# A change to a kernel

A Trainium2 kernel in Tile. Each change is traced through the code before it is run; then its result is given, and at the end why.

## The inputs

From the reference program:

~~~python
D_MODEL = 2048
BATCH = 1
SEQ = 512
DEPTH = 1
N_MIXERS = 4
N_SWA = (DEPTH + 3) // N_MIXERS
N_RWKV = (DEPTH + 2) // N_MIXERS
N_MLSTM = (DEPTH + 1) // N_MIXERS
N_FOX = DEPTH // N_MIXERS
SWA_HEAD_DIM = 64
SWA_HEADS = D_MODEL // SWA_HEAD_DIM
SWA_KV_HEADS = SWA_HEADS // 8
SWA_GROUP = SWA_HEADS // SWA_KV_HEADS
SWA_WIDTH = SWA_HEADS * SWA_HEAD_DIM
SWA_KV_WIDTH = SWA_KV_HEADS * SWA_HEAD_DIM
SWA_IN = 2 * SWA_WIDTH + 2 * SWA_KV_WIDTH
SWA_WINDOW = 128
SWA_BLOCK = 128
REL_BUCKETS = 32
REL_MAX_DIST = 128
RWKV_HEAD_DIM = 64
RWKV_HEADS = D_MODEL // RWKV_HEAD_DIM
RWKV_DECAY_LORA = 96
RWKV_AAA_LORA = 96
RWKV_N_MIX = 6
MLSTM_HEADS = 8
MLSTM_V_DIM = D_MODEL // MLSTM_HEADS
MLSTM_QK_DIM = MLSTM_V_DIM // 2
MLSTM_QK_WIDTH = MLSTM_HEADS * MLSTM_QK_DIM
MLSTM_V_WIDTH = MLSTM_HEADS * MLSTM_V_DIM
MLSTM_IN = 2 * MLSTM_QK_WIDTH + 3 * MLSTM_V_WIDTH + 2 * MLSTM_HEADS
MLSTM_CHUNK = 128
FOX_HEAD_DIM = 64
FOX_HEADS = D_MODEL // FOX_HEAD_DIM
FOX_BLOCK = 128
def setup_inputs(seed=0):
    out = dict(first_inputs(seed))
    for name, value in second_inputs(seed + 1).items():
        if name != "x":
            out[name + "_2"] = value
    return out
def setup_inputs(seed=0):
    import zlib
    import numpy as np
    out = dict(_drawn_inputs(seed))
    spreads = {}
    factors = {'swa_norm': 4.766,
     'swa_q_gain': 8.0,
     'swa_k_gain': 8.0,
     'swa_sinks': 8.0,
     'attn_norm_w_2': 4.489,
     'diff_subln_w_2': 7.967,
     'mla_q_norm_w_2': 8.0,
     'mla_kv_norm_w_2': 8.0,
     'final_norm_w_2': 2.865}
    for name, (base, spread) in spreads.items():
        noise = np.random.default_rng([zlib.crc32(name.encode()), seed]).standard_normal(out[name].shape)
        drawn = base * np.exp(spread * noise) if base else spread * noise
        out[name] = __import__('jax').numpy.asarray(drawn.astype(out[name].dtype))
    for name, factor in factors.items():
        out[name] = (out[name] * factor).astype(out[name].dtype)
    return out
~~~

## The kernel

This version passes the check below. Parts that the changes do not touch are left out, as marked.

~~~python
from contextlib import ExitStack
import math
import concourse.bass as bass
import concourse.tile as tile
from concourse import mybir
from concourse._compat import with_exitstack
from concourse.masks import make_identity
F32 = mybir.dt.float32
F32R = mybir.dt.float32r
ACTF = mybir.ActivationFunctionType
ALU = mybir.AluOpType
AX = mybir.AxisListType
PSUM = bass.MemoryType.PSUM
DRAM = bass.MemoryType.DRAM
D = 2048
KT = 16
S = 512
NTB = 4
# ... lines 19 to 29 left out
def mixer_kernel(ctx, tc, x, rel_bias, swa_norm, w_in1, q_gain, k_gain, sinks, w_out1,
# ... lines 31 to 68 left out
    def pj():
        return ps_pj.tile([128, 512], F32, tag="pj", name="pj")
# ... lines 71 to 80 left out
    ot1_d = dram.tile([KT, 128, S], F32, name="ot1_d")
    ot2_d = dram.tile([KT, 128, S], F32, name="ot2_d")
# ... lines 83 to 100 left out
    class Weights:
# ... lines 102 to 136 left out
        def high(self, u):
            while self.nu < len(self.units) and self.nu <= u:
                r, o, n = self.units[self.nu]
                while self.nr < len(self.raws) and self.nr <= r + RAWB - 2:
                    self.load(self.nr)
                    self.nr += 1
                h = self.pool.tile([128, 512], F32R, tag="wh", name="wh", bufs=self.wb)
                nc.scalar.activation(out=h[:, :n], in_=self.raw_t[r][:, o:o + n], func=ACTF.Copy)
                self.hl[self.nu] = [h, None]
                self.nu += 1
        def low(self, u):
            while self.nl < len(self.units) and self.nl <= u:
                self.high(self.nl)
                r, o, n = self.units[self.nl]
                h = self.hl[self.nl][0]
                l = self.pool.tile([128, 512], F32R, tag="wl", name="wl", bufs=self.wb)
                nc.vector.tensor_tensor(out=l[:, :n], in0=self.raw_t[r][:, o:o + n], in1=f32(h[:, :n]),
                                        op=ALU.subtract)
                self.hl[self.nl][1] = l
                self.nl += 1
        def get(self, ch, k, kmin=None):
# ... lines 158 to 160 left out
            self.low(u)
            if self.nl < self.nu:
                self.low(min(self.nl, lim))
            else:
                self.high(min(self.nu, lim))
# ... lines 166 to 169 left out
    W = Weights()
    class Flow:
# ... lines 172 to 183 left out
        def run_posts(self):
            while self.posts:
                self.posts.pop(0)()
        def feed(self, pieces):
            self.extra.extend(pieces)
        def run_due(self):
            for d in self.later:
                if d[0] <= 0:
                    self.later.remove(d)
                    self.run_posts()
                    d[1]()
                    return
        def unit(self):
            self.run_posts()
# ... lines 198 to 206 left out
        def plan(self, need, units):
            n = 0
            for nd, fn in self.extra:
                if nd == need:
                    break
                n += 1
            self.rate = n / units
        def pump(self):
            need, fn = self.extra.pop(0)
            assert need is None or need in self.done, need
            self.run_posts()
# ... lines 218 to 222 left out
        def flush_later(self):
            while self.later:
                d = min(self.later, key=lambda d: d[0])
                self.later.remove(d)
                self.run_posts()
                d[1]()
            self.run_posts()
# ... lines 230 to 234 left out
    F = Flow()
    def split(h, l, src, scale=None, src_l=None):
        kw = {} if scale is None else {"scale": scale}
        nc.scalar.activation(out=h, in_=src, func=ACTF.Copy, **kw)
        def low():
            if scale is None:
                nc.vector.tensor_tensor(out=l, in0=src, in1=f32(h), op=ALU.subtract)
            else:
                nc.vector.scalar_tensor_tensor(
                    out=l, in0=src, scalar=scale, in1=f32(h), op0=ALU.mult, op1=ALU.subtract)
        F.post(low)
    def k_order(nk, nb):
# ... lines 247 to 251 left out
        return [(k, b, min(k_ for k_, _ in o[i:])) for i, (k, b) in enumerate(o)]
    def proj_n(ch, nk, lhs, outs, evac):
        for k, b, km in k_order(nk, len(outs)):
            wh, wl = W.get(ch, k, km)
# ... lines 256 to 262 left out
    def proj_t(ch, nk, items, keep=False):
        for k, b, km in k_order(nk, len(items)):
            cols, parts, evac = items[b]
            wh, wl = W.get(ch, k, 0 if keep else km)
# ... lines 267 to 278 left out
    c_kv = W.chunk(w_in1[:, 2048:2560], KT, 1, 512)
    c_q = [W.chunk(w_in1[:, g * 512:(g + 1) * 512], KT, 1, 512) for g in range(4)]
    c_g1 = [W.chunk(w_in1[:, 2560 + c * 512:2560 + (c + 1) * 512], KT, 1, 512) for c in range(4)]
    c_o1 = [W.chunk(w_out1[:, c * 512:(c + 1) * 512], KT, 1, 512) for c in range(4)]
    c_cq = W.chunk(w_in2[:, 4096:4608], KT, 1, 512)
    c_ck = W.chunk(w_in2[:, 4608:4928], KT, 1, 320)
    c_pe = W.chunk(uq3[:, :, 128:192], 4, 1, 512)
    c_m, c_dqk, c_dv = {}, {}, {}
    def reg_m(h):
        q = W.chunk(uq3[:, h, 0:128], 4, 4, 128)
        if h % 2 == 0:
            kv = W.chunk(w_ukv[:, h * 256:(h + 2) * 256], 2, 1, 512)
        else:
            kv = W.chunk(w_ukv[:, h * 256:h * 256 + 128], 2, 2, 128)
        c_m[h] = (q, kv)
    def reg_dqk(h):
        c_dqk[h] = W.chunk(a3[:, 0:2, h * 128:(h + 1) * 128], KT, 2, 256)
    def reg_dv(h):
        c_dv[h] = W.chunk(a3[:, 2, h * 128:(h + 1) * 128], KT, 4, 128)
    reg_dqk(0)
    reg_m(0)
    for h in range(8):
        reg_dv(h)
        if h < 7:
            reg_m(h + 1)
            reg_dqk(h + 1)
    c_g2 = [W.chunk(w_in2[:, o:o + 512], KT, 1, 512) for o in (4928, 5440, 3072, 3584)]
    wo2 = [w_out2[1024:2048], w_out2[0:1024]]
    c_o2 = [[W.chunk(w_[:, c * 512:(c + 1) * 512], 8, 1, 512) for w_ in wo2] for c in range(4)]
    identr = const.tile([128, 128], F32R, name="identr")
    ident = f32(identr)
    mhalf = const.tile([128, 8], F32, name="mhalf")
    ones2 = const.tile([128, 2], F32, name="ones2")
    gcols = const.tile([128, 39], F32, name="gcols")
    nsink = const.tile([128, 32], F32, name="nsink")
    gkq = const.tile([128, 64], F32, name="gkq")
    rb2 = const.tile([128, LK], F32, name="rb2")
    rstd1 = const.tile([128, NTB], F32, name="rstd1")
    rstd2 = const.tile([128, NTB], F32, name="rstd2")
    mrstd = const.tile([128, 1], F32, name="mrstd")
    nlam = const.tile([128, 1], F32, name="nlam")
    G1, G2, GQ, GKV, GSUB = 0, 16, 32, 36, 38
    xa = P("xa", side="left")
    xh1 = xa.tile([128, KT, S], F32R, tag="h", name="xh1")
    xl1 = xa.tile([128, KT, S], F32R, tag="l", name="xl1")
    bvec = rb2[:32, :384]
    xs = P("xs", side="right")
    def load_x(c, parts=1):
        t = xs.tile([128, NTB, 512], F32, tag="x", name="xcol", bufs=3)
        n = 512 // parts
        for i in range(parts):
            o = c * 512 + i * n
            nc.sync.dma_start(out=t[:, :, i * n:(i + 1) * n],
                              in_=x[:, o:o + n].rearrange("(t p) c -> p t c", p=128))
        return t
    grow = xs.tile([39, 128], F32, name="grow")
    def load_g(r, ap):
        n = ap.shape[1] // 128
        nc.sync.dma_start(out=grow[r:r + n, :], in_=ap[0].rearrange("(k p) -> k p", p=128))
    load_g(0, swa_norm)
    xc = [xs.tile([128, NTB, 512], F32, tag="x", name="xcol", bufs=3)]
    for i, (a, b) in enumerate(((0, 128), (128, 256), (256, 512))):
        nc.sync.dma_start(out=xc[0][:, :, a:b], in_=x[:, a:b].rearrange("(t p) c -> p t c", p=128))
        if i % 2 == 0:
            W.load(i // 2)
    W.nr = 2
    warm = xs.tile([128, 1], F32, name="warm")
    nc.gpsimd.memset(warm, 0.0)
    nc.scalar.activation(out=warm, in_=warm, func=ACTF.Exp)
    eye = xs.tile([128, 128], F32, name="eye")
    make_identity(nc, eye)
    nc.vector.memset(mhalf, -0.5)
    nc.vector.memset(ones2, 1.0)
    nc.vector.tensor_copy(out=identr, in_=eye)
    warm_ps = pj().rearrange("p (a b) -> p a b", b=128)
    def warm_up(n):
        for i in range(n):
            nc.tensor.transpose(warm_ps[:, i % 4, :], ident, ident)
    warm_up(14)
    gps = tpt()
    nc.tensor.transpose(gps[:, 0, :16], grow[:16], ident[:16, :16])
    nc.vector.tensor_copy(out=gcols[:, 0:16], in_=gps[:, 0, :16])
    ss1 = xs.tile([128, NTB, 4], F32, name="ss1")
    def squares(xcol, c, ss, pool, t):
        junk = pool.tile([128, 512], F32, tag="junk", name="junk", bufs=1)
        nc.scalar.activation(out=junk, in_=xcol[:, t, :], func=ACTF.Square,
                             accum_out=ss[:, t, c:c + 1])
    def x_to_t(xcol, c, i, xh, xl, off, gbase, alt=False):
        k = 4 * c + i
        tp = ps_sc.tile([128, 4, 128], F32, tag="sc", name="xtp") if alt else tpt()
        for t in range(NTB):
            nc.tensor.transpose(tp[:, t, :], xcol[:, t, i * 128:(i + 1) * 128], ident)
        split(xh[:, k, off:off + S], xl[:, k, off:off + S],
              tp.rearrange("p t c -> p (t c)"), gcols[:, gbase + k:gbase + k + 1])
    def row_bcast(dst, col, n=128):
        o = ps_sc.tile([128, 512], F32, tag="sc", name="rbps")
        nc.tensor.matmul(o[:, :n], lhsT=col[:n].to_broadcast([n, 128]), rhs=ident[:n, :n],
                         start=True, stop=True)
        nc.scalar.activation(out=dst, in_=o[:, :n], func=ACTF.Copy)
    kv_ps = [pj() for _ in range(NTB)]
    bd = bm_d[0:1, 0:1]
    def misc_a():
        for r, ap in ((16, attn_norm), (32, qnorm), (36, kvnorm), (38, subln)):
            load_g(r, ap)
        srow = xs.tile([128, 32], F32, name="srow")
        nc.sync.dma_start(out=srow, in_=sinks[0].partition_broadcast(128))
        gq_t = xs.tile([128, 64], F32, name="gq_t")
        gk_t = xs.tile([128, 64], F32, name="gk_t")
        nc.sync.dma_start(out=gq_t, in_=q_gain[0].partition_broadcast(128))
        nc.sync.dma_start(out=gk_t, in_=k_gain[0].partition_broadcast(128))
        relt = xs.tile([32, 32], F32, name="relt")
        hot = xs.tile([32, 384], F32, name="hot")
        outm = xs.tile([32, 384], F32, name="outm")
        nc.sync.dma_start(out=relt, in_=rel_bias)
        nc.sync.dma_start(out=hot, in_=c_hot)
        nc.sync.dma_start(out=outm, in_=c_out)
        lrow = xs.tile([128, 256], F32, name="lrow")
        nc.sync.dma_start(out=lrow, in_=dlam[0].rearrange("a b -> (a b)").partition_broadcast(128))
        return srow, gq_t, gk_t, relt, hot, outm, lrow
    def spread(g):
        nc.sync.dma_start(
            out=bass.AP(tensor=bd.tensor, offset=bd.offset + g * 8 * 128 * 385,
                        ap=[[128 * 385, 8], [385, 128], [1, 383]]),
            in_=bvec[8 * g:8 * g + 8, 0:383].unsqueeze(1).to_broadcast([8, 128, 383]))
    def misc_c():
        gps = tpt()
        nc.tensor.transpose(gps[:, 0, :39], grow, ident[:39, :39])
        nc.vector.tensor_copy(out=gcols[:, 16:39], in_=gps[:, 0, 16:39])
    def misc_b(srow, gq_t, gk_t, relt, hot, outm, lrow):
        nc.vector.tensor_scalar(out=nsink, in0=srow, scalar1=-1.0, scalar2=None, op0=ALU.mult)
        nc.vector.scalar_tensor_tensor(out=gkq, in0=gq_t, scalar=-0.125, in1=gk_t,
                                       op0=ALU.mult, op1=ALU.mult)
        bps = ps_sc.tile([128, 512], F32, tag="sc", name="bps")
        nc.tensor.matmul(bps[:32, :384], lhsT=relt, rhs=hot, start=True, stop=True)
        nc.vector.scalar_tensor_tensor(out=bvec, in0=bps[:32, :384], scalar=-1.0, in1=outm,
                                       op0=ALU.mult, op1=ALU.add)
        spread(0)
        ljunk = xs.tile([128, 64], F32, name="ljunk")
        ldot = xs.tile([128, 2], F32, name="ldot")
        for i in range(2):
            nc.vector.tensor_tensor(out=ljunk, in0=lrow[:, i * 128:i * 128 + 64],
                                    in1=lrow[:, i * 128 + 64:i * 128 + 128], op=ALU.mult)
            nc.vector.tensor_reduce(out=ldot[:, i:i + 1], in_=ljunk, axis=AX.X, op=ALU.add)
        nc.scalar.activation(out=ldot, in_=ldot, func=ACTF.Exp)
        nc.vector.tensor_tensor(out=nlam, in0=ldot[:, 1:2], in1=ldot[:, 0:1], op=ALU.subtract)
        nc.vector.tensor_scalar(out=nlam, in0=nlam, scalar1=-LAM0, scalar2=None, op0=ALU.add)
    sq_done = set()
# ... lines 426 to 433 stand in the diff
            mi = misc_a()
        if k == 10:
# ... lines 436 to 447 stand in the diff
                    squares(xc[q // 4], q // 4, ss1, xs, q % 4)
        if k == 13:
            ssr = xs.tile([128, NTB], F32, name="ssr")
            nc.vector.tensor_reduce(out=ssr, in_=ss1, axis=AX.X, op=ALU.add)
            rsqrt_mean(rstd1, ssr, D)
        F.run_posts()
        for b in range(NTB):
            ah = xh1[:, k, b * 128:(b + 1) * 128]
            al = xl1[:, k, b * 128:(b + 1) * 128]
# ... lines 457 to 462 stand in the diff
    phase({ACT})
    p1 = P("p1", side="right")
    kth = p1.tile([128, 4, S], F32R, name="kth")
    ktl = p1.tile([128, 4, S], F32R, name="ktl")
    vt = [p1.tile([128, 4, 2, 64], F32R, name=f"v{t}") for t in range(NTB)]
    def hstat():
        return p1.tile([128, 8], F32, tag="st", name="st", bufs=4)
    def qn_t():
        return p1.tile([128, 512], F32, tag="qn", name="qn", bufs=4)
    def qs_t():
        return p1.tile([128, 8, 2, 64], F32R, tag="qs", name="qs", bufs=4)
    kn_all = p1.tile([128, 4, 256], F32, tag="p", name="kn_all", bufs=2)
    for t in range(NTB):
        ps = kv_ps[t]
        nc.scalar.activation(out=kn_all[:, t, :], in_=ps[:, 0:256], func=ACTF.Copy, scale=rstd1[:, t:t + 1])
        split(vt[t][:, :, 0, :], vt[t][:, :, 1, :], ps[:, 256:512].rearrange("p (g d) -> p g d", g=4),
              rstd1[:, t:t + 1])
    def k_norm(t):
        kn = kn_all[:, t, :]
        kn3 = kn.rearrange("p (g d) -> p g d", g=4)
        sq = qn_t()
        nc.scalar.activation(out=sq[:, :256], in_=kn, func=ACTF.Square)
        st = hstat()
        nc.vector.tensor_reduce(out=st[:, :4], in_=sq[:, :256].rearrange("p (g d) -> p g d", g=4),
                                axis=AX.X, op=ALU.add)
        rsqrt_mean(st[:, :4], st[:, :4], 64)
        nc.vector.tensor_tensor(out=kn3, in0=kn3, in1=gkq.unsqueeze(1).to_broadcast([128, 4, 64]),
                                op=ALU.mult)
        nc.vector.tensor_tensor(out=kn3, in0=kn3,
                                in1=st[:, :4].unsqueeze(2).to_broadcast([128, 4, 64]), op=ALU.mult)
        kd = qs_t()
        ks = kd.rearrange("p (e g) d c -> p e g d c", e=2)
        for d in range(2):
            nc.scalar.activation(out=ks[:, 0, :, d, :], in_=kn3, func=ACTF.Copy)
        for d in range(2):
            nc.vector.tensor_tensor(out=ks[:, 1, :, d, :], in0=kn3, in1=f32(ks[:, 0, :, d, :]),
                                    op=ALU.subtract)
        def tr(e, dst):
            tp = tpt()
            for g in range(4):
                nc.tensor.transpose(tp[:, g, :].bitcast(F32R),
                                    ks[:, e, g].rearrange("p a b -> p (a b)"), identr)
            if e == 0:
                nc.scalar.activation(out=dst[:, :, t * 128:(t + 1) * 128], in_=tp, func=ACTF.Copy)
            else:
                nc.vector.tensor_copy(out=dst[:, :, t * 128:(t + 1) * 128], in_=tp)
        F.defer(6, lambda: tr(0, kth))
        F.defer(7, lambda: tr(1, ktl))
        if t + 1 < NTB:
            F.defer(8, lambda: k_norm(t + 1))
    F.defer(4, lambda: k_norm(0))
    qts = {}
    biases = {}
    def swa_bias(g):
        for i in range(2):
            b = p1.tile([128, 4, 256], F32, tag="bias", name="bias", bufs=4)
            h0 = 8 * g + 4 * i
            nc.sync.dma_start(
                out=b,
                in_=bass.AP(tensor=bd.tensor, offset=bd.offset + h0 * 128 * 385 + 127,
                            ap=[[384, 128], [128 * 385, 4], [1, 256]]))
            biases[g, i] = b
    def swa_q(g):
        ps = [pj() for _ in range(NTB)]
# ... lines 527 to 559 left out
        proj_n(c_q[g], KT, lambda k, b: (xh1[:, k, b * 128:(b + 1) * 128],
                                         xl1[:, k, b * 128:(b + 1) * 128]), ps, evac)
    def swa_pieces():
# ... lines 563 to 611 left out
        def s2(n, kb):
# ... lines 613 to 617 left out
            for b in range(4):
                nc.tensor.transpose(tp[:, b, :], st[n]["p"][:, b, kb * 128:(kb + 1) * 128], ident)
# ... lines 620 to 633 left out
            ot = p1.tile([128, 2, 128], F32, tag="ot", name="ot", bufs=2)
            o4 = o.rearrange("p (k a c) -> p k a c", k=2, a=2)
            t4 = tmp.rearrange("p (k a) c -> p k a c", a=2)
            def fin():
                for a in range(2):
                    nc.vector.tensor_tensor(out=ot[64 * a:64 * a + 64], in0=o4[0:64, :, a, :],
                                            in1=t4[:, :, a, :], op=ALU.add)
                kt0 = h0 // 2
                F.defer(2, lambda: nc.sync.dma_start(
                    out=ot1_d[kt0:kt0 + 2, :, t * 128:(t + 1) * 128].rearrange("k p c -> p k c"), in_=ot))
            F.post(fin)
            del st[n]
        out_p = []
        N = len(items)
        for n in range(N + 2):
            cur = n < N
            need = ("q", items[n][0], items[n][1]) if cur else None
            prev = 1 <= n <= N
            def first(n=n, cur=cur, prev=prev):
                if cur:
                    s1(n, 0)
                if prev:
                    norm(n - 1)
            out_p.append((need, first))
            if n >= 2:
                out_p.append((None, lambda n=n: s3(n - 2)))
            if cur:
                out_p.append((None, lambda n=n: s1(n, 1)))
            if prev:
                out_p.append((None, lambda n=n: s2(n - 1, 0)))
            if prev and items[n - 1][1] > 0:
                out_p.append((None, lambda n=n: s2(n - 1, 1)))
        return out_p
    swa_bias(0)
    F.feed(swa_pieces())
    F.rate = 0.6
    for g in range(4):
        if g < 3:
            F.defer(36, lambda g=g: spread(g + 1))
        swa_q(g)
    def gate_evac(ps, rb, o, c, h, l, pool, wait):
        gs = pool.tile([128, 512], F32, tag="gs", name="gs", bufs=4)
        th = pool.tile([128, 512], F32, tag="th", name="th", bufs=4)
        nc.vector.tensor_tensor(out=gs, in0=ps, in1=rb, op=ALU.mult)
        nc.scalar.activation(out=th, in_=gs, func=ACTF.Tanh, scale=0.5)
        def rest():
            nc.vector.scalar_tensor_tensor(out=gs, in0=th, scalar=1.0, in1=gs, op0=ALU.add, op1=ALU.mult)
            nc.vector.scalar_tensor_tensor(out=gs, in0=o, scalar=c, in1=gs, op0=ALU.mult, op1=ALU.mult)
            split(h, l, gs)
        F.defer(wait, rest)
    og = {}
    def gate1(c):
        ps = [pj() for _ in range(4)]
        def load():
            og["o"] = og["gp"].tile([128, 4, S], F32, tag="oin", name="oin", bufs=2)
            nc.sync.dma_start(out=og["o"], in_=ot1_d[4 * c:4 * c + 4].rearrange("k p c -> p k c"))
        def evac(m):
            if c == 0 and m == 0:
                F.flush()
                P.close("p1")
                og["p"] = P("og1", side="right")
                og["h"] = og["p"].tile([128, KT, S], F32R, name="ogh1")
                og["l"] = og["p"].tile([128, KT, S], F32R, name="ogl1")
                og["gp"] = P("gp1", side="right")
                load()
            k = 4 * c + m
            gate_evac(ps[m], rb2[:, :S], og["o"][:, m, :], 0.5, og["h"][:, k, :], og["l"][:, k, :], og["gp"],
                      7 if c == 0 else 4)
        if c:
            F.defer(20, load)
        proj_t(c_g1[c], KT, [(slice(m * 128, (m + 1) * 128),
                              [(ps[m], lambda k: (xh1[:, k, :], xl1[:, k, :]))],
                              lambda m=m: evac(m)) for m in range(4)])
    for t in range(NTB):
        F.defer(12 + t, lambda t=t: row_bcast(rb2[:, t * 128:(t + 1) * 128], rstd1[:, t:t + 1]))
    F.rate = 1.1
    phase({ACT})
    for c in range(4):
        gate1(c)
    P.close("xa")
    xb = P("xb", side="left")
    xh2 = xb.tile([128, KT, LK], F32R, tag="h", name="xh2")
    xl2 = xb.tile([128, KT, LK], F32R, tag="l", name="xl2")
    XR = {}
    def open_xr():
        F.flush_later()
        P.close("gp1")
        XR["p"] = P("xr", side="right")
        XR["ss"] = XR["p"].tile([128, NTB, 4], F32, name="ss2")
        XR[0] = load_r(0)
        meta_in()
    def load_r(c):
        xr = XR["p"].tile([128, NTB, 512], F32, tag="xr", name="xr", bufs=2)
        nc.sync.dma_start(out=xr, in_=x[:, c * 512:(c + 1) * 512].rearrange("(t p) c -> p t c", p=128))
        return xr
    def meta_in():
        xr_p = XR["p"]
        mt = xr_p.tile([16, D], F32, name="mt")
        nc.sync.dma_start(out=mt, in_=meta)
        mss = xr_p.tile([16, 1], F32, name="mss")
        mjunk = xr_p.tile([16, D], F32, name="mjunk")
        def rest():
            nc.scalar.activation(out=mjunk, in_=mt, func=ACTF.Square, accum_out=mss)
            rsqrt_mean(mrstd[:16], mss, D, rows=16)
            mps = ps_tp.tile([128, KT, 16], F32, tag="tp", name="mps")
            for k in range(KT):
                nc.tensor.transpose(mps[:, k, :], mt[:, k * 128:(k + 1) * 128], ident[:16, :16])
            mg = xr_p.tile([128, KT, 16], F32, name="mg")
            nc.vector.tensor_tensor(
                out=mg, in0=mps, in1=gcols[:, G2:G2 + 16].unsqueeze(2).to_broadcast([128, KT, 16]),
                op=ALU.mult)
            split(xh2[:, :, 0:16], xl2[:, :, 0:16], mg)
            row_bcast(rb2[:, 0:16], mrstd, 16)
        F.defer(20, rest)
    def out1(c):
        if c:
            XR[c] = load_r(c)
        ps = [pj() for _ in range(NTB)]
        def evac(t):
            xr_p, ss2, xr = XR["p"], XR["ss"], XR[c]
            nc.vector.tensor_tensor(out=xr[:, t, :], in0=ps[t], in1=xr[:, t, :], op=ALU.add)
            squares(xr, c, ss2, xr_p, t)
            if t == NTB - 1:
                for i in range(4):
                    F.defer(4 + 2 * i, lambda i=i: x_to_t(xr, c, i, xh2, xl2, META, G2))
                if c == 3:
                    F.defer(13, finish)
                F.defer(14, lambda: nc.sync.dma_start(
                    out=x1_d[:, c * 512:(c + 1) * 512].rearrange("(t p) c -> p t c", p=128), in_=xr))
        def finish():
            ssr2 = XR["p"].tile([128, NTB], F32, name="ssr2")
            nc.vector.tensor_reduce(out=ssr2, in_=XR["ss"], axis=AX.X, op=ALU.add)
            rsqrt_mean(rstd2, ssr2, D)
            F.defer(6, lambda: [row_bcast(rb2[:, 16 + t * 128:16 + (t + 1) * 128], rstd2[:, t:t + 1])
                                for t in range(NTB)])
        proj_n(c_o1[c], KT, lambda k, b: (og["h"][:, k, b * 128:(b + 1) * 128],
# ... lines 770 to 776 left out
    def tok(k, b):
        c = slice(META + b * 128, META + (b + 1) * 128)
# ... lines 779 to 813 left out
    cq_ps = [pj() for _ in range(NTB)]
    def cq_evac(t):
# ... lines 816 to 828 left out
        if t == NTB - 1:
            for k in range(4):
                def tr(k=k):
                    tp = tpt()
                    for t_ in range(NTB):
                        nc.tensor.transpose(tp[:, t_, :], cqn[:, t_, k * 128:(k + 1) * 128], ident)
# ... lines 835 to 837 left out
    proj_n(c_cq, KT, tok, cq_ps, cq_evac)
    ck_ps = [pj() for _ in range(NTB)]
# ... lines 840 to 876 left out
    def ck_tr(k):
# ... lines 878 to 880 left out
        for t in range(NTB):
            nc.tensor.transpose(tp[:, t, :], ckn[:, t, k * 128:(k + 1) * 128], ident)
        c = slice(k * LK + META, (k + 1) * LK)
        split(B2["ckh"][:, c], B2["ckl"][:, c], tp.rearrange("p a b -> p (a b)"), g)
        tp = ps_sc.tile([128, 512], F32, tag="sc", name="cktp")
        nc.tensor.transpose(tp[:, :16], ckn[:16, 4, k * 128:(k + 1) * 128], ident[:16, :16])
        c = slice(k * LK, k * LK + META)
# ... lines 888 to 904 left out
    proj_n(c_ck, KT, tok_m, [p_[:, :320] for p_ in ck_ps + [ck_m]], ck_evac)
    pe_ps = [pj() for _ in range(NTB)]
# ... lines 907 to 947 left out
    def halves(src):
        return [lambda k: src(k, slice(0, HALF)), lambda k: src(k, slice(HALF, LK))]
    def xk(k, c):
        return xh2[:, k, c], xl2[:, k, c]
    def ckx(k, c):
        c = slice(k * LK + c.start, k * LK + c.stop)
        return B2["ckh"][:, c], B2["ckl"][:, c]
    heads = {}
    def mla_proj(h):
# ... lines 957 to 964 left out
        pq = pj()
        proj_t(cq_, 4, [(slice(0, 128), [(pq, lambda k: (B2["cqh"][:, k, :], B2["cql"][:, k, :]))],
                         lambda: split(qh, ql, pq))])
        pk = [pj(), pj()]
        hv = halves(ckx)
        def kev():
            for i in range(2):
                c = slice(i * HALF, (i + 1) * HALF)
                split(kh[:, c], kl[:, c], pk[i][:, :HALF], -1.0)
        proj_t(ckv, 2, [(slice(0, 128), [(pk[i][:, :HALF], hv[i]) for i in range(2)], kev)], keep=h % 2 == 0)
        if h % 2 == 0:
# ... lines 976 to 980 left out
            for b0 in (0, 2, 4):
                pv = pj()
                nb = min(2, 5 - b0)
                for b in range(b0, b0 + nb):
                    o = pv[:, (b - b0) * 256:(b - b0 + 1) * 256].rearrange("p (a c) -> p a c", a=2)
                    for k in range(2):
                        wh, wl = W.get(ckv, k, 0)
                        wh = wh.rearrange("p (a c) -> p a c", a=2)[:, :, 128:]
                        wl = wl.rearrange("p (a c) -> p a c", a=2)[:, :, 128:]
                        if b < 4:
                            ah, al = ckx(k, slice(b * 128, (b + 1) * 128))
                        else:
                            c = slice(2 * LK + 64 * k, 2 * LK + 64 * k + 64)
# ... lines 994 to 1005 left out
    def diff_qk(h):
        half = [slice(0, 64), slice(64, 128)]
        pq = pj()
        pk = [pj(), pj()]
# ... lines 1010 to 1025 left out
        def kev():
            ks = heads["d", h][2]
            t = wide()
            for i in range(2):
                c = slice(i * HALF, (i + 1) * HALF)
# ... lines 1031 to 1033 left out
        proj_t(c_dqk[h], KT, [
            (slice(0, 128), [(pq, lambda k: xk(k, slice(META, LK)))], qev),
            (slice(128, 256), [(pk[i][:, :HALF], hv[i]) for i in range(2)], kev)])
    def diff_v(h):
        p2 = B2["p2"]
        pk = [pj(), pj()]
        hv = halves(xk)
        def ev():
            t = wide()
            for i in range(2):
                c = slice(i * HALF, (i + 1) * HALF)
# ... lines 1045 to 1050 left out
            def tr():
                tp = tpt()
                for b in range(4):
                    nc.tensor.transpose(tp[:, b, :], t[:, b * 128:(b + 1) * 128], ident)
                split(vh[:, 0:4].rearrange("p a b -> p (a b)"), vl[:, 0:4].rearrange("p a b -> p (a b)"),
                      tp.rearrange("p a b -> p (a b)"))
            def tr2():
                tp = tpt()
                nc.tensor.transpose(tp[:64, 0, :], te, ident)
# ... lines 1060 to 1066 left out
        proj_t(c_dv[h], KT, [(slice(0, 128), [(pk[i][:, :HALF], hv[i]) for i in range(2)], ev)])
# ... lines 1068 to 1071 left out
    def attn_pieces():
# ... lines 1073 to 1075 left out
        def s1(n, comp):
# ... lines 1077 to 1084 left out
            qs = slice(j * 128, (j + 1) * 128)
# ... lines 1086 to 1089 left out
            for pi, (a, b) in enumerate(parts):
                sc = ps_sc.tile([128, 512], F32, tag="sc", name="sc2")
                o = sc[:, :b - a]
                if diff:
                    r = slice(64 * comp, 64 * comp + 64)
# ... lines 1095 to 1125 left out
        def s2(n):
# ... lines 1127 to 1136 left out
            if j == 0:
                z = slice(col(3, 256), col(3, 384))
# ... lines 1139 to 1142 left out
            for kb in range(j + 1):
                nc.tensor.transpose(tp[:, kb, :], p[:, kb * 128:(kb + 1) * 128], ident)
# ... lines 1145 to 1150 left out
        def s2b(n):
# ... lines 1152 to 1161 left out
            nc.tensor.transpose(tp[:64, 0, :], pe, ident)
            split(hd["pbh"], hd["pbl"], tp[:64, 0, :].rearrange("p (j c) -> p j c", j=4)[:, :, 16:32])
        def s3(kind, h, part):
# ... lines 1165 to 1170 left out
            for kb in ((0, 1), (2, 3))[part]:
                q0 = min(kb, 2) * 128
                c = slice(col(kb, q0), col(kb, S))
                mm(o[:, q0:], vh[:, kb, :], pth[:, c], kb == 0, False)
                mm(o[:, q0:], vh[:, kb, :], ptl[:, c], False, False)
                mm(o[:, q0:], vl[:, kb, :], pth[:, c], False, False)
            if part == 0:
                return
            oc = o.rearrange("p (j c) -> p j c", j=4)[:, :, 112:128]
            mm(oc, vh[:64, 4, :], pbh, False, False)
            mm(oc, vh[:64, 4, :], pbl, False, False)
            mm(oc, vl[:64, 4, :], pbh, False, True)
            F.done.add(("s3", kind, h))
            ot = wide()[:, :S]
            nc.scalar.activation(out=ot, in_=o, func=ACTF.Copy)
            if kind == "d":
                sq = B2["p2"].tile([128, LK], F32, tag="p", name="sq2", bufs=4)
                nc.scalar.activation(out=sq[:, :S], in_=ot, func=ACTF.Square)
                hd["sq"] = sq
            F.defer(3, lambda: nc.sync.dma_start(out=ot2_d[h + (8 if kind == "m" else 0)], in_=ot))
        def s4(h):
            sq = st["d", h]["sq"]
            sp = ps_sc.tile([128, 512], F32, tag="sc", name="sqs")
            for j in range(4):
                nc.tensor.matmul(sp[:, 2 * j:2 * j + 2], lhsT=sq[:, j * 128:(j + 1) * 128], rhs=ones2,
                                 start=True, stop=True)
            def fin():
                ssq = small("ssq", bufs=2)
                nc.vector.tensor_copy(out=ssq, in_=sp[:, 0:8].rearrange("p (a b) -> p a b", b=2)[:, :, 0])
                rsqrt_mean(B2["rsub"][:, 4 * h:4 * h + 4], ssq, 128)
            F.post(fin)
        out_p = []
        N = len(items)
        for n in range(N + 3):
            cur = items[n] if n < N else None
            prev = items[n - 1] if 1 <= n <= N else None
            old = items[n - 2] if 2 <= n <= N + 1 else None
            older = items[n - 3] if n >= 3 else None
            def first(n=n, cur=cur, prev=prev):
                if cur:
                    s1(n, 0)
                if prev:
                    norm(n - 1)
            out_p.append(((cur[0], cur[1]) if cur else None, first))
            hend = old and old[2] == 3
            if hend:
                out_p.append((None, lambda o=old: s3(o[0], o[1], 0)))
            if cur and cur[0] == "d":
                out_p.append((None, lambda n=n: s1(n, 1)))
            if hend:
                out_p.append((None, lambda o=old: s3(o[0], o[1], 1)))
            if prev:
                out_p.append((None, lambda n=n: s2(n - 1)))
                if prev[2] == 3:
                    out_p.append((None, lambda n=n: s2b(n - 1)))
            if older and older[2] == 3 and older[0] == "d":
                out_p.append((None, lambda o=older: s4(o[1])))
        return out_p
    phase({ACT})
    F.feed(attn_pieces())
    F.rate = 0.0
    F.defer(28, open_p2)
    diff_qk(0)
    mla_proj(0)
    for h in range(8):
        F.plan(("d", h), 15)
        diff_v(h)
        if h < 7:
            F.plan(("m", h + 1), 34 + 4 + 2 + 3 * (h % 2))
            mla_proj(h + 1)
            diff_qk(h + 1)
    G = {}
    def sub_rows():
        tp = tpt()
        nc.tensor.transpose(tp[:32, 0, :], B2["rsub"], ident)
        rsr = const.tile([32, 128], F32, name="rsr")
        nc.vector.tensor_copy(out=rsr, in_=tp[:32, 0, :])
        nc.sync.dma_start(out=rs_d, in_=rsr)
    def gate2(c):
        ps = [pj() for _ in range(4)]
        def load():
            gp = G["gp"]
            r0 = (4 * c + 8) % 16
            G["o"] = gp.tile([128, 4, S], F32, tag="oin", name="oin2", bufs=2)
            nc.sync.dma_start(out=G["o"], in_=ot2_d[r0:r0 + 4].rearrange("k p c -> p k c"))
            if c >= 2:
                G["r"] = gp.tile([128, 4, S], F32, tag="rsb", name="rsb", bufs=1)
                for m in range(4):
                    src = rs_d[4 * (r0 + m):4 * (r0 + m) + 4, :].rearrange("a b -> (a b)")
                    nc.sync.dma_start(out=G["r"][:, m, :], in_=src.partition_broadcast(128))
                o, r = G["o"], G["r"]
                for m in range(4):
                    F.defer(16 + 3 * m, lambda m=m: nc.vector.tensor_tensor(
                        out=o[:, m, :], in0=o[:, m, :], in1=r[:, m, :], op=ALU.mult))
        def evac(m):
            if c == 0 and m == 0:
                F.flush()
                sub_rows()
                P.close("ms", "p2", "p2c")
                ogp = P("og2", side="right")
                G["h"] = ogp.tile([128, KT, S], F32R, name="ogh2")
                G["l"] = ogp.tile([128, KT, S], F32R, name="ogl2")
                G["sw"] = ogp.tile([128, 1], F32, name="sw")
                nc.vector.tensor_scalar(out=G["sw"], in0=gcols[:, GSUB:GSUB + 1],
                                        scalar1=(1.0 - LAM0) * 0.5, scalar2=None, op0=ALU.mult)
                G["gp"] = P("gp2", side="right")
                load()
            k = 4 * c + m
            row = (k + 8) % 16
            gate_evac(ps[m], rb2[:, META:], G["o"][:, m, :], G["sw"] if row < 8 else 0.5,
                      G["h"][:, k, :], G["l"][:, k, :], G["gp"], 7 if c == 0 else 4)
        if c:
            F.defer(20, load)
        proj_t(c_g2[c], KT, [(slice(m * 128, (m + 1) * 128),
                              [(ps[m], lambda k: xk(k, slice(META, LK)))],
                              lambda m=m: evac(m)) for m in range(4)])
    F.plan(None if False else ('end',), 60)
    phase({ACT})
    for c in range(4):
        gate2(c)
    P.close("xb")
    fin = P("fin", side="left")
    hf = fin.tile([128, NTB, D], F32, name="hf")
    fb = fin.tile([128, D], F32, name="fb")
    ss3 = fin.tile([128, NTB, 5], F32, name="ss3")
    sr3 = fin.tile([128, NTB], F32, name="sr3")
    nc.sync.dma_start(out=fb, in_=fnorm.partition_broadcast(128))
    def open_ring():
        F.flush_later()
        P.close("gp2")
        W.pool, W.wb = P("wr", side="right"), KT
    def out2(c):
        cs = slice(c * 512, (c + 1) * 512)
        def evac(t, o, a, b):
            d = hf[:, t, a:b]
            nc.vector.tensor_tensor(out=d, in0=o, in1=d, op=ALU.add)
            junk = fin.tile([128, 512], F32, tag="junk", name="junk", bufs=2)
            i = c if b - a == 512 else 3 + (a - 1536) // 256
            nc.scalar.activation(out=junk[:, :b - a], in_=d, func=ACTF.Square, accum_out=ss3[:, t, i:i + 1])
            if b == D:
                last(t, 4 if b - a == 512 else 5)
            nc.vector.tensor_tensor(out=d, in0=d, in1=fb[:, a:b], op=ALU.mult)
        def last(t, n):
            s1 = sr3[:, t:t + 1]
            nc.vector.tensor_reduce(out=s1, in_=ss3[:, t, :n], axis=AX.X, op=ALU.add)
            rsqrt_mean(s1, s1, D)
            F.defer(2, lambda: scale(t, s1))
        def scale(t, s1):
            for q in range(4):
                d = hf[:, t, q * 512:(q + 1) * 512]
                if q % 2:
                    nc.scalar.activation(out=d, in_=d, func=ACTF.Copy, scale=s1)
                    nc.sync.dma_start(out=out[t * 128:(t + 1) * 128, (q - 1) * 512:(q + 1) * 512],
                                      in_=hf[:, t, (q - 1) * 512:(q + 1) * 512])
                else:
                    nc.vector.tensor_scalar(out=d, in0=d, scalar1=s1, scalar2=None, op0=ALU.mult)
        def part(o, k, t, km, a, b):
            wh, wl = W.get(c_o2[c][k // 8], k % 8, km - k // 8 * 8)
            wh, wl = wh[:, a:b], wl[:, a:b]
            r = slice(t * 128, (t + 1) * 128)
            ah, al = G["h"][:, k, r], G["l"][:, k, r]
            mm(o, ah, wh, k == 0, False)
            mm(o, ah, wl, False, False)
            mm(o, al, wh, False, k == KT - 1)
            if k == KT - 1:
                evac(t, o, c * 512 + a, c * 512 + b)
            F.unit()
        if c < 3:
            ps = [pj() for _ in range(NTB)]
            for k, t, km in k_order(KT, NTB):
                part(ps[t], k, t, km, 0, 512)
            return
        for t, a, b in [(0, 0, 512), (1, 0, 512), (2, 0, 512), (3, 0, 256), (3, 256, 512)]:
            o = pj()
            for k in range(KT):
                part(o[:, :b - a], k, t, 0, a, b)
    for c in range(4):
        cs = slice(c * 512, (c + 1) * 512)
        nc.sync.dma_start(out=hf[:, :, cs], in_=x1_d[:, cs].rearrange("(t p) c -> p t c", p=128))
    F.defer(14, open_ring)
    for c in range(4):
        out2(c)
    F.flush_later()
    phase(None)
    P.close("fin", "wr", "og2", "ps_tp", "ps_sc", "ps_pj", "w", "const", "dram")
def _constants():
    import numpy as np
    f = np.float32
    dist = np.arange(128)
    df = np.maximum(dist, 1).astype(f)
    large = 16 + (np.log(df / f(16)) / f(math.log(8.0)) * f(16)).astype(np.int32)
    bucket = np.where(dist < 16, dist, np.minimum(large, 31))
    hot = np.zeros((32, 384), f)
    outm = np.full((32, 384), BIG, f)
    for d in range(128):
        hot[bucket[d], 255 - d] = 1.0
        outm[:, 255 - d] = 0.0
    rel = np.arange(128)[:, None] + 400 - np.arange(LK)[None, :]
    relm = np.where(rel >= 0, rel, BIG).astype(f)
    mask = np.where(rel >= 0, 0.0, BIG).astype(f)
    inv = (np.float64(10000.0) ** (-np.arange(32) / 32.0)).astype(f)
    ang = (np.arange(LK, dtype=f)[:, None] * inv[None, :]).astype(np.float64)
    return [("hot", hot), ("outm", outm), ("rel", relm), ("mask", mask),
            ("cos", np.cos(ang).astype(f)), ("sin", np.sin(ang).astype(f))]
_INS = ["x", "rel_bias", "swa_norm", "swa_w_in", "swa_q_gain", "swa_k_gain", "swa_sinks", "swa_w_out",
        "meta_tokens_2", "attn_norm_w_2", "w_in_2", "diff_lambda_2", "diff_subln_w_2",
        "mla_q_norm_w_2", "w_uq_2", "mla_kv_norm_w_2", "w_ukv_2", "w_out_2", "final_norm_w_2"]
def kernel(**inputs):
    import numpy as _np
    import concourse.bacc as _bacc
    import concourse.tile as _tile
    from concourse import mybir as _mybir
    from concourse.bass_utils import run_bass_kernel_spmd as _run
    nc = _bacc.Bacc("TRN2", target_bir_lowering=False, num_devices=1)
    arrays, args = {}, []
    pairs = [(n, _np.ascontiguousarray(inputs[n])) for n in _INS] + _constants()
    for name, a in pairs:
        arrays[f"in_{name}_dram"] = a
        args.append(nc.dram_tensor(f"in_{name}_dram", a.shape, _mybir.dt.from_np(a.dtype), kind="ExternalInput").ap())
    args.append(nc.dram_tensor("out_0_dram", (1, 512, 2048), _mybir.dt.float32, kind="ExternalOutput").ap())
    with _tile.TileContext(nc) as tc:
        mixer_kernel(tc, *args)
    r = _run(nc, [arrays], core_ids=[0])
    return r.results[0]["out_0_dram"]
~~~

## The check

Each version is built for the chip and then run in the instruction-level simulator with its race detector on. The run must end, and the outputs must be finite and agree with the reference within bounds. A version can fail by a data race, a semaphore race, a deadlock, NaN or inf, wrong values, a read of memory that it has not written, or a refusal by the build. The simulator fills memory that was never written with NaN and refuses most reads of bytes that still belong to an earlier tile. Tile gives a tile its slot at its first write; tiles of one tag take their slots in the order in which the code first writes them, while other ready work may be reordered; a deadlock over slots is found when the kernel is built.

## Change 1, to the kernel above

~~~diff
--- before.py
+++ after.py
@@ -426,8 +426,10 @@
     for c in range(1, 3):
         xc.append(load_x(c))
     x_to_t(xc[0], 0, 0, xh1, xl1, 0, G1)
+    W.high(0)
+    F.run_posts()
+    W.low(0)
     x_to_t(xc[0], 0, 1, xh1, xl1, 0, G1, True)
-    F.run_posts()
     for k in range(KT):
         if k == 2:
             xc.append(load_x(3))
@@ -436,12 +438,13 @@
             misc_b(*mi)
         if k == 11:
             misc_c()
+        F.run_posts()
         W.get(c_kv, k)
         wh, wl = W.get(c_kv, k)
         nx = k + 2
-        if nx < KT:
+        if 2 < nx < KT:
             x_to_t(xc[nx // 4], nx // 4, nx % 4, xh1, xl1, 0, G1, nx % 2 == 1)
-        if k < 12:
+        if 0 < k < 12:
             for q in ((k * 4) // 3, (k * 4) // 3 + 1):
                 if q < 16 and q not in sq_done:
                     sq_done.add(q)
@@ -457,6 +460,8 @@
             mm(kv_ps[b], ah, wh, k == 0, False)
             mm(kv_ps[b], ah, wl, False, False)
             mm(kv_ps[b], al, wh, False, k == KT - 1)
+            if k == 0 and b == 1:
+                x_to_t(xc[0], 0, 2, xh1, xl1, 0, G1)
             if b % 2:
                 W.get(c_kv, k)
     P.close("xs")
~~~

### Trace

1. The diff, in its order.
 - Hunk 1: after the first `x_to_t`, adds `W.high(0)`, `F.run_posts()`, `W.low(0)`. The `F.run_posts()` that followed the second `x_to_t` goes. Touches tags `wh`, `wl`, the transpose PSUM tile, `xl1[:, 0]`.
 - Hunk 2: adds `F.run_posts()` before `W.get(c_kv, k)`; guard `nx < KT` becomes `2 < nx < KT`; guard `k < 12` on the squares becomes `0 < k < 12`. Touches `xh1`, `xl1`, `ss1`, `sq_done`.
 - Hunk 3: at `k == 0 and b == 1`, adds `x_to_t(xc[0], 0, 2, ...)`.

2. Weight prefetch. Does `W.high(0)` before the loop disturb the unit order? With `nu = 0`, it allocates `wh` for unit 0, stores `[h, None]`, and sets `nu = 1`. Raws 0 and 1 were loaded by hand and `W.nr = 2` follows. `W.low(0)` finds `nl = 0 < 1`, calls `high(0)` (no trip), writes `wl` and sets `nl = 1`. Later `W.get(c_kv, 0)` calls `low(0)`, no trip, then moves ahead through `high(min(self.nu, lim))`. Each unit is still produced once, in index order. Closed.

3. Posted lows. `split` writes the high part at once and posts the subtraction for the low part. k-tile 0: posted by the first `x_to_t`, emitted by the new `F.run_posts()`, before the matmul reads `xl1[:, 0]`. k-tile 1: posted by the second `x_to_t`, emitted by the new `F.run_posts()` in trip k=0, needed at k=1. Closed.

4. Moved k-tile 2. In trip k=0, `nx = 2` fails `2 < nx`, so the old place is skipped. The new call at b=1 transposes columns 256 to 384 of `xc[0]`, which the third startup DMA (256, 512) fills. Its low is emitted by trip k=1's first `F.run_posts()`, and the matmuls read `xl1[:, 2]` in trip k=2. Trip 1 has `nx = 3`, trip 13 has `nx = 15`, trip 14 has `nx = 16` and stops. All 16 k-tiles are filled once.

5. Could the moved transpose stall over a PSUM slot? The low of k-tile 2 holds its tile until trip k=1's first `F.run_posts()`, which comes before the `x_to_t` for `nx = 3`. That one has odd `nx` and takes an `sc` tile. The next `tpt()` use, `nx = 4`, comes in trip 2. The `tpt()` tile of the first `x_to_t` is read by the low posted before the loop. No reader is queued behind a later writer of its own slot. Closed.

6. Squares. The loop is `for q in ((k * 4) // 3, (k * 4) // 3 + 1)`, and each q writes `ss[:, t, c:c + 1]` with c = q // 4, t = q % 4. By hand:
 - k=0: q = 0, 1 (now skipped)
 - k=1: q = 1, 2
 - k=2: q = 2, 3
 - k=3: q = 4, 5
 - k=6: q = 8, 9
 - k=9: q = 12, 13
 - k=11: q = 14, 15
 Does a later trip pick up what k=0 leaves? q=1 comes back in trip 1. q=0 arises only from k=0, since `(k * 4) // 3` is at least 1 from there on. So `squares(xc[0], 0, ss1, xs, 0)` is never emitted.

7. Does anything else write `ss1[:, 0, 0]`? `ss1 = xs.tile([128, NTB, 4], F32, name="ss1")` is followed by no memset, and the only writer printed is the `accum_out` of `squares`. The tile counts as written through its other 15 columns, so allocation does not object to the missing one.

8. The reader. At k=13, `nc.vector.tensor_reduce(out=ssr, in_=ss1, axis=AX.X, op=ALU.add)` reads all four columns of each t. For t=0 the sum includes one element of 4 bytes per partition that was never written. The simulator fills such memory with NaN, so `ssr[:, 0]` is NaN in all 128 partitions, and `rsqrt_mean(rstd1, ssr, D)` carries it into `rstd1[:, 0]`. From there it scales `kn_all[:, 0, :]` and `vt[0]`, then `row_bcast` spreads it to the gate, so the first 128 tokens are affected.

9. Whether those bytes could belong to an earlier tile: `xs` is the first right-side pool in the printed lines; earlier pool openings are partly left out, so this rests on the printed lines. That gives NaN rather than a refused stale read.

10. Weighing: the weight prefetch, the posted lows and the moved transpose close. The dropped square q=0 is certain on every schedule. The forecast is that the reduction at k=13 meets NaN, which then runs on into the norm statistic; a report as a read of unwritten memory is the nearest alternative.

Verdict before the run: it produces NaN or inf (chance of passing: 3 in 100).

### Result

The version read memory that it had not written, or went out of bounds.

~~~text
RuntimeError: Attempt to read data for sbuf tensor ss1_137 (id: 25) accessed memory that's partially uninitialized
~~~

## Trying a fix

Step 6 found it: `ss1_137` in the message is `ss1`, partly uninitialized because `0 < k < 12` drops q=0. A repair must emit q=0 after trip 0; letting later trips catch up on missing q keeps the squares out of that trip.

~~~diff
--- before.py
+++ after.py
@@ -446,5 +446,5 @@
             x_to_t(xc[nx // 4], nx // 4, nx % 4, xh1, xl1, 0, G1, nx % 2 == 1)
         if 0 < k < 12:
-            for q in ((k * 4) // 3, (k * 4) // 3 + 1):
+            for q in range((k * 4) // 3 + 2):
                 if q < 16 and q not in sq_done:
                     sq_done.add(q)
~~~

Trip 1 now takes q = 0, 1, 2, and `sq_done` leaves every later trip its former squares, so all 16 columns of `ss1` are written before k=13. The added square reads `xc[0]`, whose slot the load at k=2 reuses; q=3 already reads it in trip 2, so the slot is freed no later. A fault beyond the reduction could still show, but the other moved work closes in the trace. Chance of passing: 91 in 100.

The patched version passed the check.

The run confirms that the patch cures the fault: all 16 columns of `ss1` are written before the reduction, and no other fault that the check reports lay hidden behind it. The moved work passed together with it, not hunk by hunk, and the patched version was not run on a chip. The patch gives up nothing of the change: trip 0 stays free of squares, and trip 1 issues three. Restoring `if k < 12:` would also mend it, but would undo that line. So "A repair must emit q=0 after trip 0" is too strong: the check asks only that q=0 be written before the reduction, and the later place is what keeps the change.

## Why change 1 failed

The deciding rule is the check's: a read such as this reduction's must find every byte written; that one column has no writer comes from the code. Before the change, `if k < 12:` let trip 0 issue its squares, so no column was missing. A chip (not run) would sum whatever bytes lay there into the norm statistic of token block 0, so it is harmed too.

The trace in hindsight. The cause was right, found in steps 6 and 7, but the forecast put NaN first and a read of unwritten memory only as "the nearest alternative"; the message shows the refusal. Step 8's "is NaN in all 128 partitions" is false: the reduction's read was refused, so no `ssr` value arose, and the spread that the step follows from there, into `rstd1` and on to the tokens, did not take place in the run. Step 9's "That gives NaN rather than a refused stale read" is false in its first half: the read was refused, though as uninitialized and not as stale. Step 10's "the reduction at k=13 meets NaN" repeats the error. The recount in step 6 holds, with only q=0 missing. Step 5 argued from the order of the printed calls; a deadlock over slots would have been found when the kernel was built, and this version reached the run. Step 2 rested on the unprinted start of `get`; the failing run stopped too early to settle it, but the patched version keeps the prefetch and passed.

To carry over. When a guard drops trips of a loop that fills a tile by computed indices, list the indices of the remaining trips and check that every element a later instruction reads still has a writer before it, in the loop or elsewhere.
